# A change to a kernel

A Trainium2 kernel in raw Bass. Each change is traced through the code before it is run; then its result is given, and at the end why.

## The inputs

From the reference program:

~~~python
D_MODEL = 1024
BATCH = 1
SEQ = 512
DEPTH = 2
N_MIXERS = 2
EPS = 1e-6
LRU_WIDTH = 1280
LRU_BLOCKS = 10
LRU_BLOCK_W = LRU_WIDTH // LRU_BLOCKS
LRU_CONV = 4
LRU_C = 8.0
N_HEADS = 16
HEAD_DIM = 64
N_KV = 4
GROUP = N_HEADS // N_KV
N_BRANCH = 3
CMP_BLOCK = 32
CMP_STRIDE = 16
CMP_HIDDEN = 256
SEL_BLOCK = 64
N_SELECT = 8
WINDOW = 512
Q_BLOCK = 64
FORCED_BONUS = 1e4
NEG = -1e30
Q_COLS = N_HEADS * HEAD_DIM
KV_COLS = 2 * N_KV * HEAD_DIM
NSA_IN = Q_COLS + N_BRANCH * KV_COLS + N_BRANCH * N_HEADS
D_FF = 3072
FFN_CONV = 3
GRID_W = 64
Q_BLOCK_2 = 128
N_BRANCHES = 4
BRANCH_WIDTH = 256
A_Q_HEADS = 4
A_KV_HEADS = 2
A_HEAD_DIM = 64
ROPE_THETA = 10000.0
SSM_HEADS = 4
SSM_HEAD_DIM = 64
SSM_GROUPS = 2
SSM_STATE = 128
SSM_CONV = 5
SSM_CHUNK = 128
DIFF_HEADS = 4
DIFF_QK_DIM = 32
DIFF_V_DIM = 64
REL_BUCKETS = 32
REL_MAX_DIST = 128
SGU_GROUPS = 4
SGU_GROUP_DIM = 64
SGU_CHUNK = 128
N_EXPERTS = 16
EC_CAPACITY = 2
D_FF_EXPERT = 1024
PLE_DIM = 256
IN_WIDTH = sum(IN_SIZES)
def setup_inputs(seed=0):
    out = dict(first_inputs(seed))
    for name, value in second_inputs(seed + 1).items():
        if name != "x":
            out[name + "_2"] = value
    return out
def setup_inputs(seed=0):
    import zlib
    import numpy as np
    out = dict(_drawn_inputs(seed))
    spreads = {}
    factors = {'nsa_cmp_b1': 4.101,
     'g_qnorm_2': 8.0,
     'g_knorm_2': 8.0,
     'conv_b_2': 2.722,
     'd_skip_2': 4.017,
     'lambda_q2_2': 3.868,
     'lambda_k2_2': 5.006,
     'g_sgu_2': 2.762,
     'b_spatial_2': 2.82,
     'g_ple_2': 4.461}
    for name, (base, spread) in spreads.items():
        noise = np.random.default_rng([zlib.crc32(name.encode()), seed]).standard_normal(out[name].shape)
        drawn = base * np.exp(spread * noise) if base else spread * noise
        out[name] = __import__('jax').numpy.asarray(drawn.astype(out[name].dtype))
    for name, factor in factors.items():
        out[name] = (out[name] * factor).astype(out[name].dtype)
    return out
~~~

## The kernel

This version passes the check below. Parts that the changes do not touch are left out, as marked.

~~~python
from contextlib import ExitStack, contextmanager
import numpy as np
import concourse.bass as bass
from concourse import mybir
F32 = mybir.dt.float32
U32 = mybir.dt.uint32
F32R = mybir.dt.float32r
ALU = mybir.AluOpType
ACT = mybir.ActivationFunctionType
X = mybir.AxisListType.X
P = 128
TOK = 512
TT = TOK // P
D = 1024
KD = D // P
EPS = 1e-6
# ... lines 17 to 24 left out
HEADS, KV, GROUP, HD = 16, 4, 4, 64
# ... lines 26 to 28 left out
LAYERS = 2
BW = 256
NB = 4
# ... lines 32 to 34 left out
EXPERTS = 16
# ... lines 36 to 121 left out
        self.before = []
# ... lines 123 to 142 left out
def build(nc, io):
# ... lines 144 to 153 left out
    XT = sbuf("XT", [P, KD, TOK])
    HT = sbuf("HT", [P, KD, TOK], parts=True)
# ... lines 156 to 161 left out
    SM = sbuf("SM", [P, 512])
# ... lines 163 to 166 left out
    R4 = SM[:, 308:308 + TT]
    PS = whole.enter_context(nc.psum_tensor("PS", [P, 8, TOK], F32))
    def par(name, i=0, n=1):
        at, _ = pcol[name]
        return PAR[:, bass.ds(at + i, n)]
    def cst(name, a=0, n=None):
        at, w = ccol[name]
        n = w - a if n is None else n
        return CST[:, at + a:at + a + n]
    def ar(chunk, n=1):
        return AR[:, chunk * TOK:(chunk + n) * TOK]
    def wk(chunk, n=1):
        return WK[:, chunk * TOK:(chunk + n) * TOK]
# ... lines 180 to 183 left out
    def bank(b, a=0, n=TOK):
        return PS[:, b, a:a + n]
# ... lines 186 to 211 left out
        last.update(block=None, sems=sems, stack=stack)
# ... lines 213 to 228 left out
    def stage(names):
        names = names.split()
        last["n"] += 1
        if last["block"]:
            if last["stages"] == 1 and last["stack"]:
                next_in_block(last["block"])
            last["stages"] += 1
            sems = [last["own_stack"].enter_context(nc.semaphore(f"st{last['n']}_{n}")) for n in names]
            last["own"].extend(sems)
            yield last["block"], dict(zip(names, sems))
            return
        stack = ExitStack()
        sems = [stack.enter_context(nc.semaphore(f"st{last['n']}_{n}")) for n in names]
        with nc.Block() as block:
            clear_old(block)
            yield block, dict(zip(names, sems))
        free_old()
        last["sems"], last["stack"] = sems, stack
# ... lines 247 to 254 left out
    def stream(sp, w, used):
        with sp.Fori(1, w.units // w.slots) as i:
            for j in range(w.slots):
                sp.wait_ge(used, (i - 1) * w.slots + j + 1)
                sp.dma_start(slot(w, j), w.source[bass.ds(i * w.slots + j, 1)].rearrange("a p n -> p (a n)")
# ... lines 260 to 276 stand in the diff
    def defer_act(act, s, gain, highs, prev, first=0, end=KD):
        for k in range(first, end):
            prev.x_ready(act, k)
            nc.scalar.activation(r(highs[k]), XT[:, k], ACT.Copy, scale=gain(k)).then_inc(s["x_high"], 1)
    def token_sums(pe, s, squared, count, squares, b):
        pe.wait_ge(s[squared], count)
        for t in range(TT):
            for n, square in enumerate(squares):
                mm = nc.tensor.matmul(bank(b, t, 1), square[:, t * P:(t + 1) * P], cst("ones", 0, 1),
                                      start=(n == 0), stop=(n == len(squares) - 1))
        mm.then_inc(s["summed"], 1)
    def spread_tokens(pe, s, b):
        pe.wait_ge(s["inverse"], 1)
        for t in range(TT):
            mm = nc.tensor.matmul(bank(b, t * P, P), R4[:, t:t + 1].to_broadcast([P, P]), cst("ident"), start=True, stop=True)
        mm.then_inc(s["spread"], 1)
    def token_inverse(dve, s, b, n):
        dve.wait_ge(s["summed"], 1)
        nc.vector.tensor_scalar(R4, bank(b, 0, TT), 1.0 / n, EPS, ALU.mult, ALU.add).then_inc(s["mean"], 1)
        dve.wait_ge(s["root"], 1)
        nc.vector.reciprocal(R4, R4).then_inc(s["inverse"], 1)
        dve.wait_ge(s["spread"], 1)
    def squares_act(squares, gain=None):
        for k in range(KD):
            yield nc.scalar.activation(squares[k], XT[:, k], ACT.Square, scale=gain(k) if gain else 1.0)
    def defer_root(act, s):
        act.wait_ge(s["mean"], 1)
        nc.scalar.activation(wk(9), wk(8), ACT.Sqrt).then_inc(s["deviation"], 1)
    def defer_dve(dve, s, gain, highs, lows):
        for k in range(KD):
            dve.wait_ge(s["x_high"], k + 1)
            nc.vector.scalar_tensor_tensor(out=r(lows[k]), in0=XT[:, k], scalar=gain(k),
                                           in1=r(highs[k]).bitcast(F32), op0=ALU.mult, op1=ALU.subtract).then_inc(s["x_low"], 1)
    def defer_sums(dve, s, squares, squared="squared", paired="paired"):
        add = lambda a, b: nc.vector.tensor_tensor(squares[a], squares[a], squares[b], ALU.add).then_inc(s[paired], 1)
        for k in (0, 2, 4, 6):
            dve.wait_ge(s[squared], k + 2)
# ... lines 314 to 317 left out
    def defer_pe(pe, s, squares):
        pe.wait_ge(s["paired"], 6)
        nc.tensor.matmul(bank(7), cst("ones"), squares[0], start=True, stop=False)
        nc.tensor.matmul(bank(7), cst("ones"), squares[4], start=False, stop=True).then_inc(s["summed"], 1)
    def defer_inverse(dve, s, before, between, mean=None):
        before()
        dve.wait_ge(s["summed"], 1)
        if mean:
            mean()
        else:
            nc.vector.tensor_scalar(wk(8), bank(7), 1.0 / D, EPS, ALU.mult, ALU.add).then_inc(s["mean"], 1)
        between()
        dve.wait_ge(s["deviation"], 1)
        nc.vector.reciprocal(wk(9), wk(9)).then_inc(s["inverse"], 1)
        dve.wait_ge(s["inverse"], 1)
    def r(ap):
        return bass.AP(tensor=rounded[ap.tensor.name], offset=ap.offset, ap=ap.ap)
    def high_part(out, x):
        return nc.scalar.activation(r(out), x, ACT.Copy)
# ... lines 337 to 339 left out
        nc.tensor.matmul(out, r(w_high), r(x_high), start=start, stop=False)
        nc.tensor.matmul(out, r(w_high), r(x_low), start=False, stop=False)
        return nc.tensor.matmul(out, r(w_low), r(x_high), start=False, stop=stop)
    def split_weights(pool, s, w, high, used, width=None):
        width = w.width if width is None else width
        def trip(i):
            for j in range(w.slots):
# ... lines 347 to 352 left out
                ones = cst("ones").unsqueeze(1).to_broadcast([P, width // P, P])
                nc.gpsimd.tensor_tensor(parts(r(h)), parts(x), ones, ALU.mult).then_inc(s["w_high"], 1)
                pool.wait_ge(s["w_high"], u + 1)
# ... lines 356 to 371 left out
        for k, (x_high, x_low) in enumerate(xs):
# ... lines 373 to 377 left out
    def keep_busy(b, n):
        for _ in range(n):
            nc.tensor.matmul(bank(b, 0, P), cst("ident"), cst("ident"), start=True, stop=True)
    def first_units(pe, s, high, low, banks, highs, lows, prev, split=None):
# ... lines 382 to 390 left out
        done = []
# ... lines 392 to 399 left out
    class Output:
# ... lines 401 to 412 left out
        def act_first(self, u, weights):
# ... lines 414 to 417 left out
            else:
                self.src_ready(nc.scalar, u)
                high_part(self.x_high[u], self.src(u)).then_inc(s["o_highs"], 1)
# ... lines 421 to 425 left out
        def dve(self, u, i=None, j=None):
# ... lines 427 to 431 left out
            low_part(self.src(u), self.src(u), self.x_high[j % 2]).then_inc(s["o_lows"], 1)
# ... lines 433 to 470 left out
        def add(self, m):
            nc.vector.wait_ge(self.s["o_banked"], m + 1)
            nc.vector.tensor_tensor(XT[:, m], XT[:, m], bank(m), ALU.add).then_inc(self.s["o_added"], 1)
# ... lines 474 to 487 left out
    def log1p_exp_neg(step, out, e, tmp, tmp2):
        v = nc.vector
        step(v.tensor_scalar(tmp, e, 2.0, None, ALU.add))
        step(v.reciprocal(tmp, tmp))
# ... lines 492 to 497 left out
        step(v.scalar_tensor_tensor(out=out, in0=out, scalar=2.0, in1=tmp, op0=ALU.mult, op1=ALU.mult))
# ... lines 499 to 501 left out
    t1, t2 = SM[:, 48:48 + LRU_N], SM[:, 64:64 + LRU_N]
    WH = [wk(13, 2), wk(15, 2)]
    XH, XL = [wk(k) for k in range(KD)], [HT[:, k] for k in range(KD)]
    order = [u for p in range(LRU_N // 2) for u in (4 * p, 4 * p + 2, 4 * p + 1, 4 * p + 3)]
    place_of = {u: q for q, u in enumerate(order)}
# ... lines 507 to 513 stand in the diff
            @block.sync
            def _(sp):
                xT = io["xT"].rearrange("p (k t) -> p k t", k=KD)
                def x_part(k):
                    sp.dma_start(XT[:, 2 * k:2 * k + 2], xT[:, 2 * k:2 * k + 2]).then_inc(s[f"x{k}"], 16)
                def unit(q):
                    u, j = order[q], q % lru_in.slots
                    width = D if u % 2 else SLOT_W
                    if q >= lru_in.slots:
                        before = order[q - lru_in.slots]
                        if before % 2:
                            sp.wait_ge(s["multiplied"], q - lru_in.slots + 1)
                        else:
                            sp.wait_ge(s["gates"], before // 2 + 1)
# ... lines 528 to 530 left out
                sp.dma_start(PAR[:, 0:n_par1], io["params"][:, 0:n_par1]).then_inc(s["par1"], 16)
                x_part(0)
                sp.dma_start(CST[:, 0:n_cst1], io["const"][:, 0:n_cst1]).then_inc(s["const1"], 16)
# ... lines 534 to 537 left out
                sp.dma_start(PAR[:, n_par1:], io["params"][:, n_par1:]).then_inc(s["par2"], 16)
                for q in range(2, lru_in.slots):
                    unit(q)
                sp.dma_start(CST[:, n_cst1:], io["const"][:, n_cst1:]).then_inc(s["const2"], 16)
# ... lines 542 to 544 left out
                for n in range(2):
                    sp.wait_ge(s["gates"], LRU_N - 1 + n)
                    prefetch(sp, lru_out, 3 + n)
                for j, q in ((2, 14), (3, 15), (0, 18), (1, 19)):
                    sp.wait_ge(s["multiplied"], q + 1)
# ... lines 550 to 552 left out
                sp.wait_ge(s["par2"], 16)
                sp.wait_ge(s["const2"], 16)
            def high_low(q):
                j = q % lru_in.slots
                return WH[q % 2], RING[:, j]
# ... lines 558 to 564 stand in the diff
                    nc.tensor.matmul(bank(b), r(high[:, at]), r(XH[k]), start=(k == 0), stop=False)
                    return nc.tensor.matmul(bank(b), r(low[:, at]), r(XH[k]), start=False, stop=False)
                def tails(b, q, k):
                    at = slice(k * P, (k + 1) * P)
                    return nc.tensor.matmul(bank(b), r(high_low(q)[0][:, at]), r(XL[k]), start=False, stop=(k == KD - 1))
                def unit(q):
# ... lines 571 to 573 left out
                    if n >= 2:
                        pe.wait_ge(s["y_gelu" if u % 2 else "x_copied"], n - 1)
# ... lines 576 to 578 left out
                    mm.then_inc(s["multiplied"], 1)
                def gates(n):
                    j = n % 2
                    pe.wait_ge(s["conv"], n + 1)
# ... lines 583 to 587 left out
                    mm.then_inc(s["gates"], 1)
                pe.wait_ge(s["w_split"], 1)
                for k in range(KD):
                    pe.wait_ge(s["x_high"], k + 1)
# ... lines 592 to 595 left out
                for q in range(2):
# ... lines 597 to 600 left out
                    mm.then_inc(s["multiplied"], 1)
                for p in range(LRU_N // 2):
                    unit(4 * p + 2)
                    gates(2 * p)
                    gates(2 * p + 1)
# ... lines 606 to 609 left out
                def bank_free(m):
                    if m < 2:
                        pe.wait_ge(s["x_copied"], LRU_N - 1 + m)
# ... lines 613 to 619 left out
            def _(act):
                def w_high(q):
                    j = q % lru_in.slots
                    act.wait_ge(filled[j], lru_in.before[j] + 16 * (q // lru_in.slots + 1))
                    if q >= 2:
                        act.wait_ge(s["multiplied"], q - 1)
                    high, x = high_low(q)
# ... lines 627 to 641 stand in the diff
                    act.wait_ge(s["multiplied"], place_of[2 * n] + 1)
                    if n >= 2:
                        act.wait_ge(s["conv"], n - 1)
                    nc.scalar.activation(XB[n % 2][:, LRU_K - 1:], bank(n % 2), ACT.Copy).then_inc(s["x_copied"], 1)
                def sigmoids(n):
                    j = n % 2
                    act.wait_ge(s["gates"], n + 1)
                    if n >= 2:
                        act.wait_ge(s["gated"], n - 1)
                    nc.scalar.activation(RG[j], bank(4 + j), ACT.Sigmoid, bias=par("gb0", n)).then_inc(s["r_i"], 1)
                    nc.scalar.activation(IG[j], bank(6 + j), ACT.Sigmoid, bias=par("gb1", n)).then_inc(s["r_i"], 1)
# ... lines 653 to 656 left out
                def decays(n):
                    j = n % 2
                    nc.scalar.activation(AA[j], RG[j], ACT.Exp, scale=SM[:, n + 16:n + 17]).then_inc(s["s_a"], 1)
# ... lines 660 to 663 left out
                def gelu(n):
                    j = n % 2
                    if n < LRU_N - 2:
                        act.wait_ge(s["multiplied"], place_of[2 * n + 1] + 1)
# ... lines 668 to 670 left out
                def keep_y(n):
                    act.wait_ge(s["multiplied"], place_of[2 * n + 1] + 1)
                    act.wait_ge(s["gated"], n - 1)
                    nc.scalar.activation(YB[n % 2], bank(2 + n % 2), ACT.Copy).then_inc(s["y_copied"], 1)
                def root(n):
                    act.wait_ge(s["root2"], n + 1)
                    nc.scalar.activation(SS[n % 2], SS[n % 2], ACT.Sqrt).then_inc(s["root"], 1)
                w_high(2)
                copy(0)
                w_high(3)
                copy(1)
                for p in range(LRU_N // 2):
# ... lines 683 to 690 left out
                    if not final:
                        w_high(4 * p + 5)
# ... lines 693 to 699 left out
                    if not final:
                        gelu(2 * p)
                        gelu(2 * p + 1)
                        w_high(4 * p + 6)
# ... lines 704 to 706 left out
                    if not final:
                        w_high(4 * p + 7)
# ... lines 709 to 715 left out
            def _(dve):
                v = nc.vector
                step = Steps(dve, s["dve_step"])
                for j in range(2):
                    v.memset(XB[j][:, 0:LRU_K - 1], 0.0).then_inc(s["padded"], 1)
                dve.wait_ge(s["par1"], 16)
                step(v.tensor_scalar(decay, par("a_param", 0, LRU_N), -1.0, 0.0, ALU.mult, ALU.max))
                step(v.tensor_scalar(e_neg, par("a_param", 0, LRU_N), -1.0, None, ALU.mult))
                v.tensor_tensor(e_neg, e_neg, par("a_param", 0, LRU_N), ALU.min).then_inc(s["z_ready"], 1)
                dve.wait_ge(s["e_ready"], 1)
                log1p_exp_neg(step, ndecay, e_neg, t1, t2)
                step(v.tensor_tensor(decay, decay, ndecay, ALU.add))
                step(v.tensor_scalar(decay, decay, LRU_C, None, ALU.mult))
                v.tensor_scalar(ndecay, decay, -1.0, None, ALU.mult).then_inc(s["decays"], 1)
                def w_low(q):
# ... lines 731 to 744 stand in the diff
                    dve.wait_ge(s["x_high"], k + 1)
                    low_part(XL[k], HT[:, k], XH[k]).then_inc(s["x_low"], 1)
                def conv(n):
                    j = n % 2
                    cw = lambda k: par("lru_cw", n * LRU_K + k)
                    dve.wait_ge(s["x_copied"], n + 1)
                    if n >= 2:
                        dve.wait_ge(s["gates"], n - 1)
                    step(v.tensor_scalar(XC[j], XB[j][:, 0:TOK], cw(0), par("lru_cb", n), ALU.mult, ALU.add))
# ... lines 754 to 758 left out
                    ins.then_inc(s["conv"], 1)
                def inputs(n):
                    j = n % 2
                    dve.wait_ge(s["r_i"], 2 * n + 2)
                    dve.wait_ge(s["conv"], n + 1)
                    step(v.tensor_tensor(IG[j], IG[j], XC[j], ALU.mult))
                def root2(n):
                    j = n % 2
                    dve.wait_ge(s["squares"], n + 1)
                    v.scalar_tensor_tensor(out=SS[j], in0=RG[j], scalar=1.0, in1=SS[j], op0=ALU.add,
                                           op1=ALU.mult).then_inc(s["root2"], 1)
# ... lines 770 to 774 left out
                def output(n):
                    j = n % 2
                    dve.wait_ge(s["y_gelu"], n + 1)
                    v.tensor_tensor(arc(n), SS[j], YB[j], ALU.mult).then_inc(s["gated"], 1)
                w_low(2)
                conv(0)
                conv(1)
# ... lines 782 to 811 left out
    def ffn(l, following, prev):
# ... lines 813 to 815 left out
        XH, XL = [wk(k) for k in range(KD)], [HT[:, k] for k in range(KD)]
        SQ, R = [ar(16 + k) for k in range(KD)], wk(9)
        w = ff_in[l]
        with stage("used a_scaled conv gelu gated dve_step padded" + DEFER + OUT) as (block, s):
            out = Output(s, ff_out[l], arc, lambda eng, u: eng.wait_ge(s["gated"], u + 1 if u < 2 else FF_N),
# ... lines 821 to 889 left out
                step = Steps(dve, s["dve_step"])
# ... lines 891 to 919 left out
                    v.tensor_tensor(arc(n), CV[j], bank(2 + j), ALU.mult).then_inc(s["gated"], 1)
# ... lines 921 to 940 left out
        return sum(1 if x.bias is None else 2 for x in items[0:n + 1])
# ... lines 942 to 957 left out
                    mm = nc.tensor.transpose(bank(6 + m, kb * P, P), SB[n % 3][:, m, kb * P:(kb + 1) * P], cst("ident"))
# ... lines 959 to 1045 left out
    GT = SM[:, 0:TT * 48].rearrange("p (t c) -> p t c", t=TT)
# ... lines 1047 to 1049 left out
    XH, XL = [wk(k) for k in range(KD)], [HT[:, k] for k in range(KD)]
# ... lines 1051 to 1077 left out
                        mm = nc.tensor.transpose(bank(4 + u % 2, t * P, P), FEAT[u % 2][:, t * P:(t + 1) * P], cst("ident"))
# ... lines 1079 to 1099 left out
                    mm = nc.tensor.transpose(bank(7, t * 48, 48), GATES[:, t * P:(t + 1) * P], cst("ident")[0:48, 0:48])
# ... lines 1101 to 1257 left out
    def sparse_attention():
        with stage("scored maxed exped weighed turned copied summed_v o_copied dve_step spread" + OUT) as (block, s):
# ... lines 1260 to 1299 left out
                            mm = nc.tensor.transpose(bank(6, m * P, P), SB[n % 3][:, m, 0:P], cst("ident"))
                        else:
                            for kb in range(t + 1):
                                mm = nc.tensor.transpose(bank(6 + m, kb * P, P), SB[n % 3][:, m, kb * P:(kb + 1) * P], cst("ident"))
# ... lines 1304 to 1381 left out
            def _(dve):
                v = nc.vector
                step = Steps(dve, s["dve_step"])
# ... lines 1385 to 1401 left out
                def weigh(n):
                    c, compressed, t, br = place(n)
                    dve.wait_ge(s["exped"], counted(n))
                    if compressed:
                        first = 2 * GROUP * (c // GROUP) + c % GROUP
                        gates = GT.rearrange("p t c -> p c t")[:, first:first + GROUP + 1:GROUP, :]
# ... lines 1408 to 1457 left out
    def mix_project(l, prev):
# ... lines 1459 to 1462 left out
        XH, XL = [wk(k) for k in range(KD)], [HT[:, k] for k in range(KD)]
# ... lines 1464 to 1482 left out
        with stage(sems + DEFER) as (block, s):
# ... lines 1484 to 1524 left out
                        mm = nc.tensor.transpose(bank(at, t * P, P), FEAT[v % 2][:, t * P:(t + 1) * P], cst("ident"))
# ... lines 1526 to 1532 left out
                        mm = nc.tensor.transpose(bank(6 + c, t * P, P), ar(SX + c)[:, t * P:(t + 1) * P], cst("ident"))
# ... lines 1534 to 1539 left out
                    nc.tensor.matmul(bank(6), cst("ones"), SQ1[0], start=True, stop=False)
                    nc.tensor.matmul(bank(6), cst("ones"), SQ1[4], start=False, stop=True).then_inc(s["summed1"], 1)
# ... lines 1542 to 1552 left out
                    mm = nc.tensor.transpose(bank(5, t * 8, 8), DTR[:, t * P:(t + 1) * P], cst("ident")[0:8, 0:8])
# ... lines 1554 to 1556 left out
                nc.tensor.matmul(bank(6, 0, 2), cst("ones")[0:DIFF_D], LAM[0:DIFF_D, 0:2], start=True, stop=True).then_inc(s["lam_sum"], 1)
# ... lines 1558 to 1563 left out
                    mm = nc.tensor.transpose(bank(6, t * P, P)[0:8], DA[:, t * 8:(t + 1) * 8], cst("ident"))
# ... lines 1565 to 1569 left out
                        mm = nc.tensor.transpose(bank(7, (d * TT + t) * 8, 8), rows[:, t * P:(t + 1) * P], cst("ident")[0:8, 0:8])
# ... lines 1571 to 1627 left out
            def _(act):
# ... lines 1629 to 1636 left out
                def evict_kq(i):
# ... lines 1638 to 1640 left out
                    nc.scalar.activation(ar(KQ[i]), bank(n % 4), ACT.Copy, scale=par("q_g" if i else "k_g", l)).then_inc(s["kq_free"], 1)
# ... lines 1642 to 1651 left out
                if l:
                    act.sem_inc(s["w_high"], 2)
                    act.wait_ge(prev.s["n_x_high"], 3)
                    act.sem_inc(s["x_high"], 3)
# ... lines 1656 to 1660 left out
                for ins in squares_act(SQ, None if l else column("final1_g", 0)):
                    ins.then_inc(s["squared"], 1)
# ... lines 1663 to 1666 left out
                high_part(WDTH, WDT).then_inc(s["dt_high"], 1)
# ... lines 1668 to 1670 left out
                if not l:
                    nc.scalar.activation(R1, R1, ACT.Sqrt).then_inc(s["root1"], 1)
# ... lines 1673 to 1678 left out
                nc.scalar.activation(A8, par("a_logt", 8 * l, 8), ACT.Exp).then_inc(s["a_ready"], 1)
                act.wait_ge(s["e_ready"], 1)
                nc.scalar.activation(E8, E8, ACT.Exp).then_inc(s["e_out"], 1)
                act.wait_ge(s["lam_sum"], 1)
                nc.scalar.activation(LAM[:, 0:2], bank(6, 0, 2), ACT.Exp).then_inc(s["lam_exp"], 1)
# ... lines 1684 to 1693 left out
                nc.scalar.activation(KI, KI, ACT.Sqrt).then_inc(s["k_root"], 1)
# ... lines 1695 to 1699 left out
                nc.scalar.activation(SM[:, 272:288], SM[:, 272:288], ACT.Sqrt).then_inc(s["q_root"], 1)
                nc.scalar.preload_act_table(ACT.Gelu_apprx_tanh)
# ... lines 1702 to 1712 left out
                nc.scalar.activation(SM[:, 112:116], SM[:, 112:116], ACT.Sqrt).then_inc(s["g_root"], 1)
# ... lines 1714 to 1717 left out
                high(19)
                copy_v(3, 4, P)
                high(20)
                copy_v(4, 5, 2 * P)
                high(21)
# ... lines 1723 to 1728 stand in the diff
                step = Steps(dve, s["dve_step"])
                def low(u):
                    dve.wait_ge(s["w_high"], u + 1)
                    low_part(slot(w, u % 4), slot(w, u % 4), WH[u % 3]).then_inc(s["w_split"], 1)
                def evict(name, out, scale=None):
# ... lines 1734 to 1740 left out
                def conv(i):
                    cw = lambda k: par("ssm_cw", (l * 6 + i) * SSM_K + k)
# ... lines 1743 to 1752 left out
                    ins.then_inc(s["conv"], 1)
# ... lines 1754 to 1761 left out
                lam = par("lam", 4 * l, 4)[0:DIFF_D].rearrange("p (a b) -> p a b", b=2)
# ... lines 1763 to 1770 left out
                defer_dve(dve, s, gain, XH, XL)
# ... lines 1772 to 1779 left out
                def both_means():
# ... lines 1781 to 1783 left out
                    v.scalar_tensor_tensor(out=VAR, in0=R1, scalar=EPS, in1=VAR, op0=ALU.mult, op1=ALU.add).then_inc(s["mean"], 1)
# ... lines 1785 to 1807 left out
                dve.wait_ge(s["conv"], 1)
# ... lines 1809 to 1811 left out
                dve.wait_ge(s["conv"], 2)
# ... lines 1813 to 1838 left out
                ones = cst("ones")[0:8, 0:1].to_broadcast([8, TOK])
# ... lines 1840 to 1898 left out
                    v.tensor_tensor(wk(BR + 6 + c), ar(DU + c), bank(5 + c), ALU.mult).then_inc(s["done"], 1)
# ... lines 1900 to 1948 left out
    def mixers(l):
# ... lines 1950 to 2031 left out
        XH = [ar(8 + k) for k in range(KD + 2 * NB)]
        X_ORDER = [0, 1, 2, 3, 4, 5, 6, 7, 14, 15, 8, 9, 10, 11, 12, 13]
        with stage("gated squared summed mean spread inverse root normed o_out dve_step merge_step gates_in gates free o_scaled"
# ... lines 2035 to 2090 left out
                    mm = nc.tensor.matmul(bank(2, t * P, P), R4[:, t:t + 1].to_broadcast([P, P]), cst("ident"), start=True, stop=True)
# ... lines 2092 to 2125 left out
            def _(act):
                def x_high(k):
# ... lines 2128 to 2182 left out
            def _(dve):
                v = nc.vector
                step = Steps(dve, s["dve_step"])
                def gated(c):
# ... lines 2187 to 2189 left out
                    v.tensor_tensor(wk(BR + 2 + c), wk(BR + 2 + c), ar(SZ + c), ALU.mult).then_inc(s["gated"], 1)
# ... lines 2191 to 2207 left out
                        v.tensor_scalar(R4, bank(7, 0, TT), 1.0 / BW, EPS, ALU.mult, ALU.add).then_inc(s["mean"], 1)
# ... lines 2209 to 2233 left out
                for c, b in ((0, 3), (1, 7)):
                    dve.wait_ge(s["spread"], c + 2)
                    dve.wait_ge(s["hn_copied"], c + 1)
                    v.tensor_tensor(wk(BR + 4 + c), wk(BR + 4 + c), bank(b), ALU.mult).then_inc(s["normed"], 1)
# ... lines 2238 to 2240 left out
                def unit(i, j, ahead=True):
# ... lines 2242 to 2244 left out
                    dve.wait_ge(s["gates"], n + 1)
# ... lines 2246 to 2296 left out
    PLACES = SM[:, 344:344 + TT * EXPERTS].rearrange("p (t e) -> p t e", t=TT)
    AFID = SM[:, 256:256 + TT * (EXPERTS + 1)].rearrange("p (t e) -> p t e", t=TT)
# ... lines 2299 to 2302 left out
    ALL = EXPERTS // 2 * UN
# ... lines 2304 to 2309 left out
    def hot_places(i, parity):
        out = HOTS[parity].rearrange("p t (e c) -> p t e c", e=2)
        places = PLACES[:, :, bass.ds(i * 2, 2)].unsqueeze(3).to_broadcast([P, TT, 2, CAP])
        return nc.vector.tensor_tensor(out, cst("place").unsqueeze(1).unsqueeze(1).to_broadcast([P, TT, 2, CAP]), places,
                                       ALU.is_equal)
    def route(l, prev):
        AF = AFID[:, :, 1:EXPERTS + 1]
        MX, SU, R4, MXR = (SM[:, 324 + 4 * n:328 + 4 * n] for n in range(4))
        SQ = [wk(k) for k in range(KD)]
        LT, LS = wk(16), wk(8)
        AT, PL = (wk(17 + n)[0:EXPERTS] for n in range(2))
        quad = lambda k: slice(QUAD * (k % 4), QUAD * (k % 4 + 1))
# ... lines 2322 to 2328 stand in the diff
                for u in range(EARLY, MOE_R - 2):
                    moe_load(sp, l, u)
                moe_load_piece(sp, l, MOE_R - 1, 0)
                moe_load_piece(sp, l, MOE_R - 1, 1)
                sp.dma_start(PLE_FIRST, io["ple"][l, 0][:, 0:D]).then_inc(ple_filled, 16)
                sp.wait_ge(s["summed"], 1)
                moe_load(sp, l, MOE_R - 2)
                sp.wait_ge(s["picked"], 1)
                moe_load_piece(sp, l, MOE_R - 1, 2)
            @block.tensor
            def _(pe):
                pe.wait_ge(router_in, 16 * (l + 1))
                for k in range(KD):
                    pe.wait_ge(s["scaled"], k + 1)
                    mm = nc.tensor.matmul(bank(0)[quad(k)], WR[:, k * QUAD:(k + 1) * QUAD], HT[:, k],
                                          start=(k < 4), stop=(k >= 4))
                mm.then_inc(s["logits_in"], 1)
                for k in range(KD):
                    pe.wait_ge(s["squared"], k + 1)
                    mm = nc.tensor.matmul(bank(7)[quad(k)], cst("ones", 0, QUAD), SQ[k], start=(k < 4), stop=(k >= 4))
                mm.then_inc(s["sums_in"], 1)
                pe.wait_ge(s["logits_out"], 1)
                for t in range(TT):
                    mm = nc.tensor.matmul(bank(1, t * EXPERTS, EXPERTS), LT[:, t * P:(t + 1) * P], cst("fold"),
# ... lines 2353 to 2357 left out
                mm.then_inc(s["summed"], 1)
                keep_busy(2, 14)
                pe.wait_ge(s["aff_ready"], 1)
                for t in range(TT):
                    mm = nc.tensor.transpose(bank(0, t * P, P)[0:EXPERTS], AF[:, t], cst("ident"))
                mm.then_inc(s["aff_t"], 1)
                for t in range(TT):
                    for half in range(2):
                        n = 2 * t + half
                        if n >= 4:
                            pe.wait_ge(s["tok_out"], n - 3)
                        for k in range(4):
                            mm = nc.tensor.transpose(bank(2 + n % 4, k * P, P), HT[:, 4 * half + k, t * P:(t + 1) * P], cst("ident"))
# ... lines 2371 to 2381 stand in the diff
                    prev.x_ready(act, k)
                    nc.scalar.activation(SQ[k], XT[:, k], ACT.Square).then_inc(s["squared"], 1)
                act.wait_ge(s["logits_in"], 1)
                nc.scalar.activation(LT, bank(0), ACT.Copy).then_inc(s["logits_out"], 1)
                nc.scalar.preload_act_table(ACT.Sqrt)
                act.wait_ge(s["mean"], 1)
                nc.scalar.activation(R4, R4, ACT.Sqrt).then_inc(s["root"], 1)
                nc.scalar.preload_act_table(ACT.Exp)
                act.wait_ge(s["dve_step"], 3)
                for t in range(TT):
                    nc.scalar.activation(AF[:, t], bank(1, t * EXPERTS, EXPERTS), ACT.Exp, bias=MXR[:, t:t + 1],
                                         scale=R4[:, t:t + 1], accum_out=SU[:, t:t + 1]).then_inc(s["act_exp"], 1)
                for n in range(8):
                    act.wait_ge(s["tok_t"], n + 1)
                    nc.scalar.activation(HN[:, n // 2, (n % 2) * TOK:(n % 2 + 1) * TOK], bank(2 + n % 4), ACT.Copy,
                                         scale=R4[:, n // 2:n // 2 + 1]).then_inc(s["tok_out"], 1)
            @block.vector
            def _(dve):
                v = nc.vector
                step = Steps(dve, s["dve_step"])
                for k in range(KD):
                    prev.add(k)
                    prev.x_ready(dve, k)
                    v.tensor_scalar(HT[:, k], XT[:, k], par("moe_g", l * KD + k), None, ALU.mult).then_inc(s["scaled"], 1)
                dve.wait_ge(s["sums_in"], 1)
                v.tensor_copy(LS, bank(7)).then_inc(s["sums_out"], 1)
                dve.wait_ge(s["summed"], 1)
                v.tensor_scalar(R4, bank(6, 0, TT), 1.0 / D, EPS, ALU.mult, ALU.add).then_inc(s["mean"], 1)
                dve.wait_ge(s["logits_t"], 1)
                step(v.tensor_reduce(MX, logits(), X, ALU.max, negate=True))
                dve.wait_ge(s["root"], 1)
                step(v.reciprocal(R4, R4))
                step(v.tensor_tensor(MXR, MX, R4, ALU.mult))
                dve.wait_ge(s["act_exp"], TT)
                step(v.reciprocal(SU, SU))
# ... lines 2417 to 2432 stand in the diff
        XE_FLAT = [HT[:, 0:2].rearrange("p a t -> p (a t)"), wk(2, 2)]
        XE = [x.rearrange("p (k c) -> p k c", k=KD) for x in XE_FLAT]
        HID = SG = HT[:, 4:6]
        YH, YL = HT[:, 6:8], HT[:, 2:4]
        HI = wk(16, 2).rearrange("p (k c) -> p k c", k=KD)
        CM = wk(18)
        ID, VALUE = SM[:, 0:1], SM[:, 1:2]
        class After:
            def __init__(self, s):
                self.s = s
            def x_ready(self, eng, k):
                eng.wait_ge(self.s["added"], (PAIRS - 1) * KD + k + 1)
# ... lines 2445 to 2450 left out
        with stage("used first_in first_out x_in x_out silu hidden turned h_out y_high y_low combs back added hots sel_in sel_out n_high n_low") as (block, s):
# ... lines 2452 to 2459 left out
            def _(pe):
                def token_step(i, parity, k):
                    if k == 0:
                        pe.wait_ge(s["hots"], i)
# ... lines 2464 to 2493 left out
                def back_step(i, k, final=False):
# ... lines 2495 to 2499 left out
                    if final and k in (2, 3):
                        pe.wait_ge(s["added"], i * KD + (k - 1))
                    if not final and k == 4:
                        pe.wait_ge(s["added"], i * KD + 4)
# ... lines 2504 to 2599 left out
                        v.tensor_tensor(XT[:, k], XT[:, k], bank(back_bank(k, final)), ALU.add).then_inc(s["added"], 1)
# ... lines 2601 to 2637 left out
    def embed(l, prev):
        w = ple_w[l]
        SG, PR, PE_ = [wk(10 + j) for j in range(4)], [wk(14 + j) for j in range(4)], extra(0, 2)
        WH = PLE_HIGH
        XH, XL = [wk(k) for k in range(KD)], [HT[:, k] for k in range(KD)]
        PH, PL = [extra(2 + k) for k in range(2)], [PE_[:, k * TOK:(k + 1) * TOK] for k in range(2)]
        SQ, R = [ar(10 + k) for k in range(KD)], wk(9)
        with stage("p_in p_high p_low gates_in scaled_in gates free products added last_squared last_paired n_high n_low x_read n_x_high" + DEFER) as (block, s):
            class After:
                def __init__(self, s):
                    self.s = s
                def x_ready(self, eng, k):
                    eng.wait_ge(s["added"], k + 1)
# ... lines 2651 to 2662 left out
            def _(pe):
# ... lines 2664 to 2670 left out
                for k in range(KD):
                    pe.wait_ge(s["x_high"], k + 1)
# ... lines 2673 to 2686 left out
                for n in range(KD):
                    j = n % 4
                    if n >= 2:
                        pe.wait_ge(s["w_split"], n + 1)
                        if n == 3:
                            pe.wait_ge(s["mean"], 1)
                        if n >= 4:
                            pe.wait_ge(s["free"], n - 3)
                        mm = in_unit(w, j, 4 + j, WH, list(zip(XH, XL)))
                        if n == KD - 1:
                            mm.then_inc(s["x_read"], 1)
                    in_unit(w, j, j, WH, list(zip(PH, PL)), KD).then_inc(s["gates_in"], 1)
# ... lines 2699 to 2701 left out
            def _(act):
                high = lambda u: weight_high(act, s, w, u, u % 4, u // 4, WH, s["gates_in"])
                act.sem_inc(s["w_high"], 2)
                gain = column("ple_g", l * KD)
                defer_act(act, s, gain, XH, prev, 0, 2)
                arrived(act, w, 1)
                high_part(WH[1], slot(w, 1)).then_inc(prev.s["n_high"], 1)
                defer_act(act, s, gain, XH, prev, 2)
                act.wait_ge(s["p_in"], 16)
                for k in range(2):
                    high_part(PH[k], PL[k]).then_inc(s["p_high"], 1)
                arrived(act, w, 0)
                high_part(WH[0][:, D:], slot(w, 0)[:, D:]).then_inc(s["p_high"], 1)
                for ins in squares_act(SQ):
                    ins.then_inc(s["squared"], 1)
# ... lines 2717 to 2719 left out
                for n in range(KD):
                    if n + 4 < KD:
                        high(n + 4)
                    if n == KD - 1 and l + 1 < LAYERS:
                        act.wait_ge(s["x_read"], 1)
                        for k in range(3):
                            act.wait_ge(s["added"], k + 1)
                            nc.scalar.activation(r(XH[k]), XT[:, k], ACT.Copy, scale=par("mix_g", (l + 1) * KD + k)).then_inc(s["n_x_high"], 1)
                    act.wait_ge(s["scaled_in"], n + 1)
                    nc.scalar.activation(SG[n % 4], SG[n % 4], ACT.Sigmoid).then_inc(s["gates"], 1)
                    if n in (4, 5) and l + 1 < LAYERS:
                        arrived(act, mix_in[l + 1], n - 4)
                        high_part(MIX_HIGH[n - 4], slot(mix_in[l + 1], n - 4)).then_inc(s["n_high"], 1)
# ... lines 2733 to 2738 stand in the diff
                low = lambda u: weight_low(dve, s, w, u, u % 4, WH)
                dve.sem_inc(s["w_split"], 2)
                defer_dve(dve, s, column("ple_g", l * KD), XH, XL)
                for k in range(2):
                    dve.wait_ge(s["p_high"], k + 1)
                    low_part(PL[k], PL[k], PH[k]).then_inc(s["p_low"], 1)
# ... lines 2745 to 2748 left out
                for n in range(KD):
# ... lines 2750 to 2753 left out
                    dve.wait_ge(s["gates"], n + 1)
                    v.tensor_tensor(PR[n % 4], SG[n % 4], bank(n % 4), ALU.mult).then_inc(s["free"], 1)
                    dve.wait_ge(s["free"], n + 1)
                    v.tensor_tensor(XT[:, n], XT[:, n], PR[n % 4], ALU.add).then_inc(s["added"], 1)
                    if n in (4, 5) and l + 1 < LAYERS:
# ... lines 2759 to 2761 left out
                    if n >= 3 and l == LAYERS - 1:
# ... lines 2763 to 2769 left out
    for l in range(LAYERS):
        with joined():
            route(l, mixers(l))
        with joined():
            after = embed(l, experts(l))
            if l + 1 < LAYERS:
                mix_project(l + 1, after)
    LAST = [ar(10), ar(16), ar(17)]
    with stage("squared summed mean root inverse spread normed stored") as (block, s):
        @block.tensor
        def _(pe):
            token_sums(pe, s, "squared", 1, LAST, 0)
            spread_tokens(pe, s, 1)
        @block.scalar
        def _(act):
            nc.scalar.activation(LAST[2], XT[:, KD - 1], ACT.Square).then_inc(s["squared"], 1)
            act.wait_ge(s["mean"], 1)
            nc.scalar.activation(R4, R4, ACT.Sqrt).then_inc(s["root"], 1)
        @block.vector
        def _(dve):
            token_inverse(dve, s, 0, D)
            for k in range(KD):
                nc.vector.scalar_tensor_tensor(out=HT[:, k], in0=XT[:, k], scalar=par("final_g", k), in1=bank(1),
                                               op0=ALU.mult, op1=ALU.mult).then_inc(s["normed"], 1)
        @block.sync
        def _(sp):
            for k in range(KD):
                sp.wait_ge(s["normed"], k + 1)
                sp.dma_start(io["out"][:, k * TOK:(k + 1) * TOK], HT[:, k]).then_inc(s["stored"], 16)
# ... lines 2799 to 2808 left out
def lay_out(a):
# ... lines 2810 to 2822 left out
    par = np.zeros((P, n), np.float32)
# ... lines 2824 to 2926 left out
~~~

## The check

Each version is built for the chip and then run in the instruction-level simulator with its race detector on. The run must end, and the outputs must be finite and agree with the reference within bounds. A version can fail by a data race, a semaphore race, a deadlock, NaN or inf, wrong values, a read of memory that it has not written, or a refusal by the build. The simulator fills memory that was never written with NaN and refuses most reads of bytes that still belong to an earlier tile. The race detector takes semaphore waits and drains, with what follows from them, as order. Queue order serves between TensorE's matmuls and transposes, except in the row-tile case below; on another engine it does not order a compute instruction's write after an earlier compute instruction's read, whatever the distance. It also counts as data races, when nothing orders them, two engines on one PSUM bank and 32-partition quadrant, reads included; two matmuls from different row tiles of one tiling mode into one bank and quadrant; and two Pool instructions in which different Q7 cores both read or both write the same 16 partitions, the cores being counted from each operand's start partition. A wait on an engine's compute instruction covers its earlier compute instructions. Most reads of SBUF or PSUM bytes last written under another tensor's name are refused, padding included.

## Change 1, to the kernel above

~~~diff
--- before.py
+++ after.py
@@ -260,17 +260,8 @@
                              ).then_inc(filled[w.ring[j]], 16)
     def arrived(pe, w, j, i=0):
         pe.wait_ge(filled[w.ring[j]], w.before[j] + 16 * (i + 1))
-    NORM = " squared summed mean deviation inverse normed"
+    NORM = " squared summed mean inverse normed"
     SPLIT = " x_high x_low w_high w_split"
-    def split_act(act, s, highs):
-        for k in range(KD):
-            act.wait_ge(s["normed"], k + 1)
-            high_part(highs[k], HT[:, k]).then_inc(s["x_high"], 1)
-    def norm_pe(pe, s):
-        for k in range(KD):
-            pe.wait_ge(s["squared"], k + 1)
-            mm = nc.tensor.matmul(bank(7), cst("ones"), wk(k), start=(k == 0), stop=(k == KD - 1))
-        mm.then_inc(s["summed"], 1)
     DEFER = " squared paired summed mean deviation inverse x_high x_low w_high w_split"
     def column(name, at):
         return lambda k: par(name, at + k)
@@ -507,7 +498,7 @@
     n_par1 = pcol["ffn_g"][0]
     n_cst1 = ccol["mean64"][0]
     def recurrent():
-        with stage("x0 x1 x2 x3 par1 par2 const1 const2 multiplied gates x_copied conv root2 gated dve_step" + NORM
+        with stage("x0 x1 x2 x3 par1 par2 const1 const2 multiplied gates x_copied conv root2 gated dve_step spread root4 added" + NORM
                    + SPLIT + " e_ready decays r_i s_a squares y_gelu root padded z_ready y_copied" + OUT) as (block, s):
             out = Output(s, lru_out, arc, lambda eng, u: eng.wait_ge(s["gated"], u + 1),
                          [extra(2 * b, 2) for b in range(2)], [extra(4 + b) for b in range(2)])
@@ -558,7 +549,12 @@
             @block.tensor
             def _(pe):
                 pe.wait_ge(s["const1"], 16)
-                norm_pe(pe, s)
+                for k in range(KD - 1):
+                    pe.wait_ge(s["squared"], k + 1)
+                    keep_busy(7, 6)
+                token_sums(pe, s, "added", KD - 1, [wk(0)], 5)
+                spread_tokens(pe, s, 6)
+                keep_busy(7, 6)
                 def heads(b, q, k):
                     at = slice(k * P, (k + 1) * P)
                     high, low = high_low(q)
@@ -627,15 +623,19 @@
                     high_part(high, x[:, 0:D]).then_inc(s["w_high"], 1)
                 act.wait_ge(s["z_ready"], 1)
                 nc.scalar.activation(e_neg, e_neg, ACT.Exp).then_inc(s["e_ready"], 1)
+                nc.scalar.preload_act_table(ACT.Sqrt)
                 for k in range(KD):
                     if k % 2 == 0:
                         act.wait_ge(s[f"x{k // 2}"], 16)
                     nc.scalar.activation(wk(k), XT[:, k], ACT.Square).then_inc(s["squared"], 1)
                 w_high(0)
                 act.wait_ge(s["mean"], 1)
-                nc.scalar.activation(wk(9), wk(8), ACT.Sqrt).then_inc(s["deviation"], 1)
-                w_high(1)
-                split_act(act, s, XH)
+                nc.scalar.activation(R4, R4, ACT.Sqrt).then_inc(s["root4"], 1)
+                for k in range(KD):
+                    if k == 3:
+                        w_high(1)
+                    act.wait_ge(s["normed"], k + 1)
+                    high_part(XH[k], HT[:, k]).then_inc(s["x_high"], 1)
                 act.wait_ge(s["decays"], 1)
                 act.wait_ge(s["padded"], 2)
                 def copy(n):
@@ -731,14 +731,19 @@
                     high, x = high_low(q)
                     dve.wait_ge(s["w_high"], q + 1)
                     low_part(x[:, 0:D], x[:, 0:D], high).then_inc(s["w_split"], 1)
+                for k in range(1, KD):
+                    dve.wait_ge(s["squared"], k + 1)
+                    if k > 1:
+                        dve.wait_ge(s["added"], k - 1)
+                    v.tensor_tensor(wk(0), wk(0), wk(k), ALU.add).then_inc(s["added"], 1)
                 dve.wait_ge(s["summed"], 1)
-                v.tensor_scalar(wk(8), bank(7), 1.0 / D, EPS, ALU.mult, ALU.add).then_inc(s["mean"], 1)
+                v.tensor_scalar(R4, bank(5, 0, TT), 1.0 / D, EPS, ALU.mult, ALU.add).then_inc(s["mean"], 1)
+                dve.wait_ge(s["root4"], 1)
+                v.reciprocal(R4, R4).then_inc(s["inverse"], 1)
                 w_low(0)
-                dve.wait_ge(s["deviation"], 1)
-                v.reciprocal(wk(9), wk(9)).then_inc(s["inverse"], 1)
-                dve.wait_ge(s["inverse"], 1)
+                dve.wait_ge(s["spread"], 1)
                 for k in range(KD):
-                    v.scalar_tensor_tensor(out=HT[:, k], in0=XT[:, k], scalar=par("lru_g", k), in1=wk(9),
+                    v.scalar_tensor_tensor(out=HT[:, k], in0=XT[:, k], scalar=par("lru_g", k), in1=bank(6),
                                            op0=ALU.mult, op1=ALU.mult).then_inc(s["normed"], 1)
                 w_low(1)
                 for k in range(KD):
@@ -1723,6 +1728,7 @@
                 for c in range(2):
                     act.wait_ge(s["free"], freed(unit["z0"] + c))
                     nc.scalar.activation(ar(SZ + c), ar(SZ + c), ACT.Silu).then_inc(s["gate_z"], 1)
+                nc.scalar.preload_act_table(ACT.Exp)
             @block.vector
             def _(dve):
                 v = nc.vector
@@ -2322,7 +2328,7 @@
         VALS = wk(19)[0:EXPERTS, 0:CAP]
         logits = lambda: bank(1, 0, TT * EXPERTS).rearrange("p (t e) -> p t e", t=TT)
         with stage("scaled squared logits_in logits_out logits_t sums_in sums_out summed mean root act_exp aff_ready aff_t tok_t tok_out "
-                   "picked places_t hots dve_step") as (block, s):
+                   "picked marked places_t hots dve_step") as (block, s):
             @block.sync
             def _(sp):
                 sp.wait_ge(prev.s["o_banked"], KD)
@@ -2371,11 +2377,12 @@
                         mm.then_inc(s["tok_t"], 1)
                 pe.wait_ge(s["tok_out"], 5)
                 keep_busy(2, 42)
-                pe.wait_ge(s["picked"], 1)
-                for t in range(TT):
-                    mm = nc.tensor.transpose(bank(6, t * EXPERTS, EXPERTS), PL[:, t * P:(t + 1) * P],
-                                             cst("ident")[0:EXPERTS, 0:EXPERTS])
-                mm.then_inc(s["places_t"], 1)
+                for a, x, done in ((1, AT, "marked"), (0, PL, "picked")):
+                    pe.wait_ge(s[done], 1)
+                    for t in range(TT):
+                        mm = nc.tensor.transpose(bank(6, (a * TT + t) * EXPERTS, EXPERTS), x[:, t * P:(t + 1) * P],
+                                                 cst("ident")[0:EXPERTS, 0:EXPERTS])
+                    mm.then_inc(s["places_t"], 1)
             @block.scalar
             def _(act):
                 for k in range(KD):
@@ -2417,16 +2424,20 @@
                 v.tensor_tensor(AF, AF, SU.unsqueeze(2).to_broadcast([P, TT, EXPERTS]), ALU.mult).then_inc(s["aff_ready"], 1)
                 step(v.tensor_copy(AFID[:, :, 0:1], cst("tok_p").unsqueeze(2)))
                 dve.wait_ge(s["aff_t"], 1)
-                step(v.tensor_copy(AT, bank(0)[0:EXPERTS]))
                 for r in range(CAP // 8):
                     best = VALS[:, r * 8:(r + 1) * 8]
-                    step(v.max(best, AT))
-                    step(v.match_replace(AT, best, AT, -1.0))
-                step(v.tensor_scalar(AT, AT, 0.0, None, ALU.is_lt))
-                step(v.tensor_tensor_scan(PL, cst("ones")[0:EXPERTS, 0:1].to_broadcast([EXPERTS, TOK]), AT, 0.0, ALU.mult, ALU.add))
-                v.tensor_tensor(PL, PL, AT, ALU.mult).then_inc(s["picked"], 1)
+                    left = AT if r else bank(0)[0:EXPERTS]
+                    step(v.max(best, left))
+                    step(v.match_replace(AT, best, left, -1.0))
+                v.tensor_scalar(AT, AT, 0.0, None, ALU.is_lt).then_inc(s["marked"], 1)
+                dve.wait_ge(s["marked"], 1)
+                v.tensor_tensor_scan(PL, cst("ones")[0:EXPERTS, 0:1].to_broadcast([EXPERTS, TOK]), AT, 0.0, ALU.mult, ALU.add
+                                     ).then_inc(s["picked"], 1)
+                turned = lambda a: bank(6, a * TT * EXPERTS, TT * EXPERTS).rearrange("p (t e) -> p t e", t=TT)
                 dve.wait_ge(s["places_t"], 1)
-                step(v.tensor_copy(PLACES, bank(6, 0, TT * EXPERTS).rearrange("p (t e) -> p t e", t=TT)))
+                step(v.tensor_copy(PLACES, turned(1)))
+                dve.wait_ge(s["places_t"], 2)
+                step(v.tensor_tensor(PLACES, PLACES, turned(0), ALU.mult))
                 hot_places(0, 0).then_inc(s["hots"], 1)
     def experts(l):
         PAIRS = EXPERTS // 2
@@ -2733,6 +2744,8 @@
                     if n and l == LAYERS - 1:
                         act.wait_ge(s["added"], n)
                         nc.scalar.activation(SQ[n - 1], XT[:, n - 1], ACT.Square).then_inc(s["last_squared"], 1)
+                if l == LAYERS - 1:
+                    nc.scalar.preload_act_table(ACT.Sqrt)
             @block.vector
             def _(dve):
                 v = nc.vector
~~~

### Trace

1. Hunks in order.
- `NORM` loses "deviation"; `split_act` and `norm_pe` are deleted.
- The `recurrent` stage gains semaphores spread, root4, added.
- `recurrent` TensorE: `keep_busy(7, 6)`, `token_sums` into bank 5 from `wk(0)`, `spread_tokens` into bank 6 from `R4`.
- `recurrent` ScalarE: Sqrt preload, Sqrt in place on `R4`, `w_high(1)` moved into the `x_high` loop at k = 3.
- `recurrent` VectorE: `wk(1..7)` summed into `wk(0)`; mean and reciprocal in `R4`; `HT[:, k]` scaled by bank 6.
- `mix_project` and `embed`: one table preload each.
- `route`: new semaphore marked; `AT` and `PL` both transposed into bank 6; the first `max`/`match_replace` read bank 0; `PLACES` becomes a product.

2. The sum in `wk(0)`. At k = 1 VectorE waits squared ≥ 2, which covers both ScalarE writes. At k = 2 it waits squared ≥ 3 and added ≥ 1; at k = 7 squared ≥ 8 and added ≥ 6. The final count is 7, and `token_sums` waits added ≥ `KD - 1` = 7. The counts agree.

3. Bank 5. With one square, each t writes column t with start and stop true. The Trainium skill, PSUM — Partial Sum Buffer, states that a starting matmul clears written-bits and leaves data, so columns 0..3 survive. VectorE reads `bank(5, 0, TT)` after summed ≥ 1. Partition p of column t holds the sum for token 128t + p. TensorE next writes banks 4 + j and 6 + j in `gates`, behind conv, which VectorE raises after its reads of banks 5 and 6.

4. `R4` is `SM[:, 308:312]`, apart from `t1` at 48, `t2` at 64 and the decay columns at 16 + n. The chain: VectorE write, mean, ScalarE Sqrt, root4, reciprocal, inverse, four matmuls into bank 6, spread, the scaling. Each link is a wait. The wait spread ≥ 1 also orders `XT` and `par("lru_g")` through squared and par1. One PSUM input beside an SBUF scalar is legal. Bank 7 is touched here by TensorE alone. `cst("ident")` is read after const1 only; whether "ident" lies below `ccol["mean64"][0]` is decided by the left-out column table.

5. Does `high_part(XH[k], ...)` overwrite `wk(k)` too early? It waits normed ≥ k + 1, which follows spread, hence summed (TensorE's read of `wk(0)`) and added ≥ 7 (VectorE's reads of `wk(1..7)`). That covers it.

6. Deadlock from the moved `w_high(1)`? ScalarE: `w_high(0)`, mean, root4, normed 1..3, `w_high(1)`, normed 4..8. VectorE: `w_low(0)` needs w_high ≥ 1, issued before the mean wait; all eight normed increments precede `w_low(1)`. For q = 1, `w_high` waits only on a DMA. No cycle forms. The deleted waits on deviation and inverse are replaced by root4 and spread. Any further use of deviation in the left-out part of this stage is not printed.

7. `route`, bank 0. Writer: four TensorE transposes, aff_t. VectorE waits aff_t ≥ 1; at r = 0 `max` and `match_replace` each take one PSUM tensor, partitions 0..15, with fp32 outputs in SBUF. `match_replace` writes every element of `AT`, so r ≥ 1 reads written bytes. ScalarE's earlier read of bank 0 is covered by logits_out, waited by TensorE before the transposes. TensorE meanwhile works in banks 2..5. Whether the builder accepts PSUM for these two instructions, the printed lines do not show; the same PSUM page lists the match pairs as exempt from its one-input limit.

8. `route`, values. With `EXPERTS` = 16 and `TT` = 4, a = 1 fills columns 64..127 with the mask and a = 0 fills columns 0..63 with the scan. `PLACES` = mask × scan, element by element the same as the old `PL * AT` transposed. `AT` is read by TensorE after marked and by the scan after marked; both only read SBUF. VectorE's earlier read of `bank(6, 0, TT)` precedes marked on its queue, so that wait covers it.

9. `route`, bank 6 in time. TensorE: wait marked ≥ 1, transposes T1 into columns 64..127, places_t = 1; wait picked ≥ 1, transposes T0 into columns 0..63, places_t = 2. VectorE: scan, picked = 1; wait places_t ≥ 1; `step(v.tensor_copy(PLACES, turned(1)))`; wait places_t ≥ 2; the product.
Is the copy ordered against T0? The copy follows T1 only. T0 follows picked, which is raised by the scan, issued before the copy, so it says nothing of the copy. No TensorE wait on dve_step stands between the two trips of the loop. The reverse order, T0 before the copy, would need places_t ≥ 2, and that wait comes after the copy.
Both accesses span partitions 0..127 of bank 6, so all four quadrants are shared. The columns are disjoint, but the check counts two engines on one bank and quadrant, and the Trainium skill, PSUM — Partial Sum Buffer, reports collisions for disjoint columns of one bank as well. In practice both start together when the scan ends. In the old code the single read came after the single set of transposes. This pair has no ordering on any schedule.

10. The remaining places. The preloads touch no data; they are the last ScalarE instructions of their stages or stand before the squares. places_t is raised twice, by TensorE alone and in order, and marked once, so each wait has one meeting increment. Net semaphore growth is two in `recurrent` and one in `route`; no total can be formed.

11. Weighing. The `recurrent` changes close on printed waits, apart from the unseen position of "ident". In `route` of the first layer, the VectorE copy of `turned(1)` and the TensorE transposes of `PL` meet in bank 6 with nothing between them. That holds on every schedule and ranks above the unshown build questions. The forecast is a data race by PSUM bank conflict.

Verdict before the run: it fails with a data race (chance of passing: 4 in 100).

### Result

The version failed with a data race.

~~~text
PsumBankConflict: PSUM bank conflict (core 0): PE WRITE(PS) and the earlier DVE READ(PS) both use PSUM bank 6, partitions 0-31, and nothing orders them: the earlier instruction is DVE instruction #1888 and engine PE is only synchronized with DVE instructions through #1887.
Prior Instruction I-11851 : DVE TensorCopy wait:S[st10_places_t]>=1 out=[dt.float32@SM_set+344:[[512, 128], [1, 64]]] in=[dt.float32@PS_set+3136:[[4096, 128], [1, 64]]]  update:S[st10_dve_step]++1
Current Instruction I-11713 :  PE Matmult wait:S[st10_picked]>=1 out=[dt.float32@PS_set+3072:[[4096, 128], [1, 16]]] in=[dt.float32@CST_set:[[3686, 16], [1, 16]], dt.float32@WK_set+9216:[[10240, 16], [1, 128]]] start_tensor_calc=True stop_tensor_calc=True is_transpose=True tile_size=(32, 128) tile_position=(0, 0) 
~~~

## Trying a fix

Step 9 found it: DVE #1888 is the copy of `turned(1)` at 3136 = 6 · 512 + 64; the PE write at 3072 is T0's first transpose. `picked` covers only DVE #1887, the scan. Giving T0 bank 7 keeps the overlap that an added wait would end.

~~~diff
--- before.py
+++ after.py
@@ -2381,5 +2381,5 @@
                     pe.wait_ge(s[done], 1)
                     for t in range(TT):
-                        mm = nc.tensor.transpose(bank(6, (a * TT + t) * EXPERTS, EXPERTS), x[:, t * P:(t + 1) * P],
+                        mm = nc.tensor.transpose(bank(7 - a, t * EXPERTS, EXPERTS), x[:, t * P:(t + 1) * P],
                                                  cst("ident")[0:EXPERTS, 0:EXPERTS])
                     mm.then_inc(s["places_t"], 1)
@@ -2434,5 +2434,5 @@
                 v.tensor_tensor_scan(PL, cst("ones")[0:EXPERTS, 0:1].to_broadcast([EXPERTS, TOK]), AT, 0.0, ALU.mult, ALU.add
                                      ).then_inc(s["picked"], 1)
-                turned = lambda a: bank(6, a * TT * EXPERTS, TT * EXPERTS).rearrange("p (t e) -> p t e", t=TT)
+                turned = lambda a: bank(7 - a, 0, TT * EXPERTS).rearrange("p (t e) -> p t e", t=TT)
                 dve.wait_ge(s["places_t"], 1)
                 step(v.tensor_copy(PLACES, turned(1)))
~~~

The copy now reads bank 6 while T0 writes bank 7. VectorE's latest earlier reads of the two banks, `LS` from bank 7 and the mean from bank 6, precede `marked`, for which TensorE waits. The product waits for both `places_t` increments. No count or space total changes. Left-out lines that use bank 7 beside this, or a later fault in experts or the second layer that the first one hid, remain the risk; it looks small. Chance of passing: 90 in 100.

The patched version passed the check.

The patched version passed the check; it was not run on a chip. The pass confirms the two edits together. They cure the fault: the `PL` transposes and the copy may still overlap, but in different banks. No wait was added and no part of the change given up; what it costs is a second bank. One phrase is too narrow: "`picked` covers only DVE #1887" should read through #1887, since a wait on an engine's compute instruction covers its earlier compute instructions as well.

## Why change 1 failed

The deciding rule comes from the check: two engines on one bank and quadrant need an order between them, whatever the columns. The Trainium skill, PSUM — Partial Sum Buffer, agrees. The original kernel was safe because its one read followed its one set of transposes through places_t.

A run on a chip could go wrong if the two accesses meet in time: that page reports a collision error and wrong reads even for disjoint columns (not run on a chip here).

The trace in hindsight. The forecast was right, and step 9 decided it.

Step 3 rested on the left-out body of `gates` for its banks, though the printed `sigmoids` reads `bank(4 + j)` and `bank(6 + j)`. Step 4 rested on the left-out column table for "ident", and step 6 on left-out uses of deviation. The patched version keeps all three places unchanged, so these doubts are settled for the check.

In step 4, "Bank 7 is touched here by TensorE alone" holds for the norm part only: later in the stage ScalarE reads bank 7 in `sigmoids` at j = 1, after its wait on gates.

The pass also settles step 7: the build accepts `max` and `match_replace` reading bank 0. The trace named no second fault.

To carry over. Any two accesses by different engines to one PSUM bank and quadrant need an order, reads included. When a change splits one TensorE result into two sets there that another engine reads one after the other, check whether the read of the first set is ordered against the writes of the second. If it is not, either add that order or give the two sets different PSUM banks or quadrants, since disjoint columns do not separate them.
